# A change to a kernel

A Trainium2 kernel in Tile. Each change is traced through the code before it is run; then its result is given, and at the end why.

## The inputs

From the reference program:

~~~python
D_MODEL = 1024
BATCH = 1
SEQ = 256
DEPTH = 1
MEM_LEN = 256
D_CONV = D_MODEL
CONV_KERNEL = 31
D_SHORT = D_MODEL
SHORT_KERNEL = 3
D_POOL = D_MODEL
POOL_WINDOWS = (2, 4, 8, 16)
N_POOL_GROUPS = 4
POOL_GROUP = D_POOL // N_POOL_GROUPS
N_BRANCHES = 3
D_IN_PROJ = 2 * D_CONV + 3 * D_SHORT + D_POOL + N_BRANCHES * D_MODEL
N_XHEADS = 4
XHEAD_DIM = D_MODEL // N_XHEADS
N_EXPERTS = 32
TOP_K = 4
D_EXPERT = D_MODEL
SWIGLU_LIMIT = 7.0
SWIGLU_ALPHA = 1.702
EXPERT_BLOCK = 128
DEEPNORM_ALPHA = float((2 * DEPTH) ** 0.25)
DEEPNORM_BETA = float((8 * DEPTH) ** -0.25)
LN_EPS = 1e-5
DEPTH_2 = 2
HEAD_DIM = 64
N_SB_HEADS = 8
N_MOBA_HEADS = 8
N_ATT_HEADS = N_SB_HEADS + N_MOBA_HEADS
ATT_W = N_ATT_HEADS * HEAD_DIM
SB_QBLOCK = 128
MOBA_BLOCK = 256
MOBA_TOPK = 3
MOBA_QBLOCK = 32
N_RET_HEADS = 4
RET_DK = D_MODEL // N_RET_HEADS
RET_DV = 2 * RET_DK
RET_QK_W = N_RET_HEADS * RET_DK
RET_V_W = N_RET_HEADS * RET_DV
RET_CHUNK = 128
D_FF = -(-8 * D_MODEL // 768) * 256
def setup_inputs(seed=0):
    out = dict(first_inputs(seed))
    for name, value in second_inputs(seed + 1).items():
        if name != "x":
            out[name + "_2"] = value
    return out
def setup_inputs(seed=0):
    import zlib
    import numpy as np
    out = dict(_drawn_inputs(seed))
    spreads = {}
    factors = {'mem_ln_g': 4.962,
     'mem_ln_b': 2.891,
     'ln_a_b': 4.214,
     'b_a_out': 3.791,
     'b_gu': 8.0,
     'b_down': 8.0,
     'ret_gn_2': 2.883}
    for name, (base, spread) in spreads.items():
        noise = np.random.default_rng([zlib.crc32(name.encode()), seed]).standard_normal(out[name].shape)
        drawn = base * np.exp(spread * noise) if base else spread * noise
        out[name] = __import__('jax').numpy.asarray(drawn.astype(out[name].dtype))
    for name, factor in factors.items():
        out[name] = (out[name] * factor).astype(out[name].dtype)
    return out
~~~

## The kernel

This version passes the check below. Parts that the changes do not touch are left out, as marked.

~~~python
import math
from collections import deque
from contextlib import ExitStack
import numpy as np
import concourse.bass as bass
import concourse.tile as tile
from concourse import mybir
from concourse._compat import with_exitstack
F32 = mybir.dt.float32
F32R = mybir.dt.float32r
I32 = mybir.dt.int32
AF = mybir.ActivationFunctionType
# ... lines 13 to 15 left out
D = 1024
T = 256
NCH = 8
NE = 32
CAP = 64
DFF = 2816
NFF = DFF // 128
# ... lines 23 to 29 stand in the diff
QP = ()
HB = 3
PJ = (2, 2, 2, 3, 4, 4)
FIRST = 0
QKV = [('k', 0), ('q', 0), ('v', 0), ('k', 1), ('q', 1), ('v', 1)]
NB = 3
TP = 7
UTAP = 4
AHD = (0, 0, 0, 2)
AZ = 4
LAG = ((1, 1), (1, 1))
# ... lines 41 to 60 stand in the diff
    ("mem_ln_g", 8), ("mem_ln_b", 8), ("b_in", 72), ("conv_a_w", 31 * 8), ("conv_a_b", 8),
    ("ln_a_g", 8), ("ln_a_b", 8), ("b_a_out", 8), ("conv_b_w", 24), ("pool_scale", 8),
    ("ln1_g", 8), ("ln1_b", 8), ("ln2_g", 8), ("ln2_b", 8), ("ln3_g", 8), ("ln3_b", 8),
    ("ada_b_2", 96), ("norm_gains_2", 32), ("ret_gn_2", 16), ("final_norm_2", 8), ("c_2", 8),
# ... lines 65 to 74 left out
def _pack(slices):
    n = len(slices)
    while len(slices) % 16:
        slices.append(slices[-1])
# ... lines 79 to 90 left out
def host_layout(inp):
    A = {k: np.asarray(v) for k, v in inp.items()}
# ... lines 93 to 98 left out
    for n, w in VECS:
        v = A[n]
        if n == "conv_a_w":
# ... lines 102 to 109 left out
    sec = {"a1": 0, "a2": 1, "gb": 2, "gc": 3, "v": 4, "pool": 5, "ga": 6, "gb_": 7, "gc_": 8}
    def wi(s, j):
        return _slices(win, slice(sec[s] * 1024 + j * 256, sec[s] * 1024 + j * 256 + 256))
    sl = []
# ... lines 114 to 122 stand in the diff
        sl += wi("gc_", j)
    for j in range(4):
        sl += wi("gb_", j) + _slices(A["w_b_out"][0], _blk(j))
    for j in range(4):
        sl += wi("ga", j)
    for n, js in (("w_xk", (0, 4)), ("w_xv", (0, 4)), ("w_a_out", (0, 4)), ("w_mix_out", (0, 4)), ("w_xq", (0, 4)), ("w_xo", (0, 4))):
        for j in range(*js):
            sl += _slices(A[n][0], _blk(j))
    r["wpre"], _ = _pack(sl)
    ada = A["ada_w_2"].transpose(1, 0, 2).reshape(1024, 12288)
    r["wadb"] = np.ascontiguousarray(ada.T.reshape(24, 4, 128, 1024).transpose(0, 2, 1, 3))
    r["cb"] = np.ascontiguousarray(np.broadcast_to(A["c_2"], (128, 1024)))
# ... lines 135 to 137 left out
    sl = []
    for n, half in QKV:
        for j in range(2):
            sl += _slices({"k": wk, "q": wq, "v": wv}[n], _blk(2 * half + j))
    for rows in ((slice(512, 1024), slice(0, 512)) if FIRST else (slice(0, 512), slice(512, 1024))):
        for j in range(4):
            sl += _slices(A["att_w_o_2"][0][rows], _blk(j))
# ... lines 145 to 152 left out
    sl += ffn(0)
    ri = A["ret_w_in_2"][0]
    for h in range(4):
        for j in range(2):
            sl += _slices(ri, _blk(16 + 2 * h + j))
        sl += _slices(ri, _blk(h)) + _slices(ri, _blk(4 + h))
        for j in range(2):
            sl += _slices(ri, _blk(8 + 2 * h + j))
    for rows in (slice(0, 1536), slice(1536, 2048)):
        for j in range(4):
            sl += _slices(A["ret_w_o_2"][0][rows], _blk(j))
    sl += ffn(1)
    r["wpost"], _ = _pack(sl)
    r["rw"] = np.ascontiguousarray(A["router_w"][0].reshape(8, 128, NE).transpose(1, 0, 2))
    r["rb"] = np.ascontiguousarray(np.broadcast_to(A["router_b"][0][None], (128, NE)))
    r["wgu"] = np.ascontiguousarray(A["w_gu"][0].reshape(NE // 2, 2, NCH, 128, 2 * D).transpose(0, 2, 3, 1, 4))
# ... lines 169 to 180 left out
    cst.append(np.broadcast_to(ci.reshape(1, 64), (128, 64)))
# ... lines 182 to 193 left out
    caus = np.where(k[:, None] >= q[None, :], 0.0, NEG)
# ... lines 195 to 199 left out
    for h in range(4):
        lg = np.log1p(-(2.0 ** (-5.0 - h)))
        d = q[None, :] - k[:, None]
        d0 = np.where(d >= 0, np.exp(lg * np.maximum(d, 0)), 0.0)
# ... lines 204 to 207 left out
INS = ["xT", "memT", "cols", "wpre", "wadb", "cb", "wpost", "rw", "rb", "wgu", "wdn", "bgu", "bdn", "cst", "cst2", "cst3", "cst4", "dec"]
class Weights:
    GR = 4
    def __init__(self, B, dram, share):
        self.B, self.dram, self.share = B, dram, share
        self.i = self.j = 0
        self.ready = deque()
        self.ins = ()
# ... lines 216 to 219 left out
    def load(self, g, parts=None):
        if parts is None and (g in self.raw or g >= self.dram.shape[0]):
# ... lines 222 to 228 left out
    def split(self, eng=None):
        g, s = divmod(self.j, 16)
        self.load(g)
        nc = self.B.nc
        src = self.raw[g][:, s:s + self.GR, :]
        if self.aside and self.j // self.GR in self.aside:
            eng = nc.gpsimd
        if self.j in self.place:
            wh, wl = self.place.pop(self.j)
        else:
            wh = self.B.wp.tile([128, self.GR, 256], F32R, tag="wh", name="wh")
            wl = self.B.wp.tile([128, self.GR, 256], F32R, tag="wl", name="wl")
        self.ins = (nc.scalar.activation(wh, src, AF.Copy).ins,
                    (eng or nc.vector).tensor_tensor(wl, src, wh.bitcast(F32), op=ALU.subtract).ins)
        self.ready.append((wh, wl))
        self.j += self.GR
        if s + self.GR == 16:
            del self.raw[g]
    def prefetch(self, n, eng=None):
        while self.j < self.i + n * self.GR:
            self.split(eng)
    def next(self):
        k = self.i % self.GR
        if k == 0:
            if self.i == self.j:
                self.split()
            self.cur = self.ready.popleft()
        self.i += 1
        return self.cur[0][:, k, :], self.cur[1][:, k, :]
# ... lines 258 to 260 left out
def program(ctx: ExitStack, tc: tile.TileContext, A, out, stop=None):
# ... lines 262 to 265 left out
    V, S, G, PE = nc.vector, nc.scalar, nc.gpsimd, nc.tensor
    cp = ctx.enter_context(tc.tile_pool(name="cp", bufs=1))
    B.raw = ctx.enter_context(tc.tile_pool(name="raw", bufs=RB))
    tp = ctx.enter_context(tc.tile_pool(name="tp", bufs=TP))
    ps = ctx.enter_context(tc.tile_pool(name="ps", bufs=4, space=PSUM))
    def tmp(shape=(128, 256), tag="t", dt=F32, bufs=None):
        return tp.tile(list(shape), dt, tag=tag, name="tmp_" + tag, bufs=bufs)
    def psum(shape, tag="mm", bufs=None):
        return ps.tile(list(shape), F32, tag=tag, name="ps_" + tag, bufs=bufs)
    X0 = cp.tile([128, NCH, T], F32, name="X0")
# ... lines 276 to 291 left out
    def col(name, c, w=1):
        return cols[:, COL[name] + c:COL[name] + c + w]
    S.activation(tmp((128, 1), tag="junk", bufs=2), eps5, AF.Sigmoid)
# ... lines 295 to 299 left out
    bg = deque()
    def paced():
        es = ExitStack()
        for i in (*wst.ins, *also):
            es.enter_context(tc.issue_after(i))
        return es
# ... lines 306 to 313 left out
    spare = [lambda: None]
    class Part:
        def __init__(self, st, XH, XL, width):
            self.st, self.XH, self.XL, self.width = st, XH, XL, width
            self.pts = [psum([128, width]) for _ in range(2)]
            self.k = 0
        def run(self, n):
            for k in range(self.k, self.k + n):
                wh, wl = self.st.next()
# ... lines 323 to 328 left out
    def product(st, XH, XL, kcs, evac, taps=0, width=T, mid={}, rest=None, ahead=0):
        spare[0]()
        pts = [psum([128, width]) for _ in range(2)]
        n = len(kcs)
        with ExitStack() as es:
            for i, kc in enumerate(kcs):
                wh, wl = st.next()
                if i in mid:
                    es.enter_context(tc.issue_after(mid[i]()))
# ... lines 338 to 349 left out
        if rest is None:
            out()
        else:
            rest.append(out)
        pump(taps % 2)
    def product_tok(st, XH, XL, kcs, evac, taps=0):
        spare[0]()
        pts = [psum([128, 256]) for _ in range(2)]
        n = len(kcs)
        for i, kc in enumerate(kcs):
            wh, wl = st.next()
# ... lines 361 to 373 left out
    def columns(H, L, *vs):
        for k, v in enumerate(vs):
            split(H[:, :, T + k], L[:, :, T + k], v)
    def scaled(H, L, c, x, g):
        i = S.activation(H[:, c, :T], x, AF.Copy, scale=g)
        V.scalar_tensor_tensor(L[:, c, :T], x, g, H[:, c, :T].bitcast(F32), op0=ALU.mult, op1=ALU.subtract)
        return i.ins
# ... lines 381 to 384 left out
    def split(dst_h, dst_l, src):
        return (S.activation(dst_h, src, AF.Copy).ins,
                V.tensor_tensor(dst_l, src, dst_h.bitcast(F32), op=ALU.subtract).ins)
    def behind(*ins):
        es = ExitStack()
        for i in ins:
            es.enter_context(tc.issue_after(i))
        return es
    def spread(dst, v, E):
        for t in range(2):
            d = tmp((128, 128))
            if E is S:
                i = S.activation(d, ident, AF.Copy, scale=v[:, t:t + 1])
            else:
                i = E.tensor_scalar(d, ident, v[:, t:t + 1], None, op0=ALU.mult)
            j = PE.matmul(dst[:, t * 128:t * 128 + 128], ones, d, start=True, stop=True)
        return j.ins
    class Stat:
        def __init__(self, center):
            self.center = center
            self.n = 0
            self.ins = None
            self.t = tp.tile([128, 2, T], F32, tag="stat", name="stat", bufs=2)
            self.late = []
        def add(self, r):
            n = self.n
            self.n += 1
            sq = self.t[:, 0, :]
            q = sq if n == 0 else tmp(tag="sq", bufs=2) if n > 5 else tmp()
            self.ins = S.activation(q, r, AF.Square).ins
            if n > 5:
                self.late.append((q, r))
            elif n == 0:
                if self.center:
                    G.tensor_copy(self.t[:, 1, :], r)
            else:
                if self.center:
                    G.tensor_tensor(self.t[:, 1, :], self.t[:, 1, :], r, op=ALU.add)
                G.tensor_tensor(sq, sq, q, op=ALU.add)
        def finish(self, eps, bank=False):
            self.sums()
            self.roots(eps, bank)
            return self.nm
        def sums(self):
            with behind(self.ins):
                S.activation(tmp((128, 1), tag="junk", bufs=2), eps5, AF.Sqrt)
            self.e = e = psum([128, 2, 2], tag="st", bufs=2)
            for i in range(1 + self.center):
                for t in range(2):
                    w = slice(128 * t, 128 * t + 128)
                    xs = [self.t[:, i, w]] + [x[i][:, w] for x in self.late]
                    for n, x in enumerate(xs):
                        i_ = PE.matmul(e[:, i, t:t + 1], x, mean[:, 0:1], start=(n == 0), stop=(n == 2))
            return i_.ins
        def roots(self, eps, bank=False):
            e = self.e
            rs = tmp((128, 2), tag="rs", bufs=2)
            mu = None
            if self.center:
                nm, m2 = tmp((128, 2), tag="nm", bufs=2), tmp((128, 2), tag="m2", bufs=2)
                V.tensor_scalar(nm, e[:, 1], -1.0, None, op0=ALU.mult)
                V.tensor_tensor(m2, nm, nm, op=ALU.mult)
                V.tensor_tensor(rs, e[:, 0], m2, op=ALU.subtract)
                S.activation(rs, rs, AF.Sqrt, bias=eps)
                if bank:
                    both = psum([128, 2, T], tag="st", bufs=2)
                    mu = both[:, 0]
                    spread(mu, nm, S)
                else:
                    b = psum([128, T], tag="st", bufs=2)
                    spread(b, nm, V)
                    mu = tmp(tag="mu", bufs=1)
                    S.activation(mu, b, AF.Copy)
            else:
                S.activation(rs, e[:, 0], AF.Sqrt, bias=eps)
            V.reciprocal(rs, rs)
            b = both[:, 1] if bank else psum([128, T], tag="st", bufs=2)
            i_ = spread(b, rs, S)
            self.nm = mu, b
            return i_
    line = []
    def normal(src, dst, H, L, c, nm, g, b, func=None, bank=False):
        mu, rs = nm
        x = src[:, c, :]
        if c == 0:
            line.clear()
# ... lines 471 to 477 stand in the diff
            y = psum([128, T], tag="tp", bufs=2)
            S.activation(y, t, func, bias=b)
            line.append(split(H[:, c, :], L[:, c, :], y)[1])
            return
        if H is not None:
            S.activation(H[:, c, :], t, AF.Identity, bias=b)
            line.append(V.scalar_tensor_tensor(L[:, c, :], t, b, H[:, c, :].bitcast(F32), op0=ALU.add, op1=ALU.subtract).ins)
        if dst is not None:
            if H is None and c % 2:
                S.activation(dst[:, c, :], t, AF.Identity, bias=b)
            else:
                G.tensor_scalar(dst[:, c, :], t, b, None, op0=ALU.add)
# ... lines 490 to 492 left out
    ADA = cp.tile([128, 96], F32, name="ADA")
    late = deque([*range(6), 8, 9, 6, 7, 10, 11, 14, 15, 12, 13, 16, 17, 20, 21, 18, 19, 22, 23])
    vec = [None, 0, 0]
# ... lines 496 to 510 stand in the diff
    def vector_ada(n=1):
        for _ in range(n):
            if vec[0] is None:
                if not coming:
                    ada_load()
                if not coming:
                    return
                vec[:] = [coming[0][0], 0, coming.popleft()[1]]
# ... lines 519 to 533 stand in the diff
    rwx = cp.tile([128, NCH, 33], F32, name="rwx")
    rc = cp.tile([128, 2, NE], F32, name="rc")
    gain_ = cp.tile([128, 4, 8], F32, name="gain_")
    sc = cp.tile([128, NCH, 4], F32, name="sc")
    kc = cp.tile([128, 4], F32, name="kc")
    k12 = cp.tile([128, 2, NCH], F32, name="k12")
    mod = ADA.rearrange("p (l s c) -> p l s c", l=2, s=6)
    def gain(n):
        l, i = divmod(n, 2)
        V.scalar_tensor_tensor(gain_[:, n], mod[:, l, 1 + 3 * i], 1.0, col("norm_gains_2", 8 * n, 8), op0=ALU.add, op1=ALU.mult)
    def norm_constants():
        g, b = col("ln3_g", 0, 8), col("ln3_b", 0, 8)
        G.memset(sc[:, :, 0], 1.0 / D)
        V.scalar_tensor_tensor(sc[:, :, 1], g, 1.0 / D, g, op0=ALU.mult, op1=ALU.mult)
        V.scalar_tensor_tensor(sc[:, :, 2], g, 1.0 / D, b, op0=ALU.mult, op1=ALU.mult)
        V.scalar_tensor_tensor(sc[:, :, 3], b, 1.0 / D, b, op0=ALU.mult, op1=ALU.mult)
        p = psum([128, NCH, 4], tag="tp", bufs=2)
# ... lines 551 to 554 left out
        V.tensor_tensor(k12[:, 0], g, gain_[:, 0], op=ALU.mult)
        V.tensor_tensor(k12[:, 1], b, gain_[:, 0], op=ALU.mult)
    def router_constants():
        rw = tmp((128, NCH, NE))
        nc.sync.dma_start(rw, A["rw"])
# ... lines 560 to 568 stand in the diff
        for k in range(NCH):
# ... lines 570 to 575 stand in the diff
        B.wp = wp
        def pair(tag, dt=F32):
            t = pre.tile([128, 2, NCH, T], F32, tag=tag, name="pair" + tag)
            t = t if dt is F32 else t.bitcast(dt)
# ... lines 580 to 582 left out
        cvap = pre.tile([128, NCH * (T + 288)], F32, tag="B", name="cvap")
        CV = cvap[:, :NCH * T].rearrange("p (c t) -> p c t", c=NCH)
        ap_ = cvap[:, NCH * T:].rearrange("p (c t) -> p c t", c=NCH)
        XH, XL = pair("A", F32R)
        for h in range(2):
            s = slice(4 * h, 4 * h + 4)
            split(XH[:, s], XL[:, s], X0[:, s])
# ... lines 590 to 599 stand in the diff
                w = ap_[:, c, 2 + k:2 + k + T]
                t = tmp(tag="n", bufs=NB)
                S.activation(t, w, AF.Copy, scale=col("conv_a_w", c * 31 + k))
                if side:
                    G.tensor_tensor(side[0], side[0], t, op=ALU.add)
# ... lines 605 to 615 stand in the diff
            product(wst, XH, XL, R8, lambda m, p: a1.append(p), taps=TAPS[0])
            def glu(m, p, j=j):
                c = 2 * j + m
                sg = tmp()
                S.activation(sg, p, AF.Sigmoid, bias=col("b_in", 8 + c))
                V.scalar_tensor_tensor(ap_[:, c, 32:32 + T], a1[m], col("b_in", c), sg, op0=ALU.add, op1=ALU.mult)
            product(wst, XH, XL, R8, glu, taps=TAPS[0])
            conv_ops(2 * j)
            conv_ops(2 * j + 1)
        PH, PL = pair("C", F32R)
        pads = cp.tile([128, 3 * 544 + 516], F32, tag="z", name="pads")
# ... lines 627 to 634 stand in the diff
            for i in range(j + 1):
                sh = 1 << i
                d = wa[i % 2]
                G.tensor_tensor(d[:, :, 16:], src[:, :, 16:], src[:, :, 16 - sh:272 - sh], op=ALU.add)
# ... lines 639 to 643 left out
            G.tensor_tensor(hd, src[:, :, 16:32], cinv[:, 16 * j:16 * j + 16].unsqueeze(1).to_broadcast([128, 2, 16]), op=ALU.mult)
            G.tensor_tensor(pd[:, :, 0:16], hd, up[:, :, 16:32], op=ALU.subtract)
            split(PH[:, 2 * j:2 * j + 2], PL[:, 2 * j:2 * j + 2], pd)
        YH, YL = pair("D", F32R)
# ... lines 648 to 654 stand in the diff
                S.activation(t, p, AF.Identity, bias=col("b_in", 24 + 2 * j + m))
                gcs.append(t)
            product(wst, XH, XL, R8, gate_c, taps=TAPS[2])
            us = []
            def v_bc(m, p, j=j):
                c = 2 * j + m
                q = cvp[m]
                V.scalar_tensor_tensor(q[:, 2:], p, col("b_in", 32 + c), gcs[m], op0=ALU.add, op1=ALU.mult)
                u = tmp()
                S.activation(u, q[:, 0:T], AF.Copy, scale=col("conv_b_w", c * 3))
                for k in (1, 2):
                    V.scalar_tensor_tensor(u, q[:, k:k + T], col("conv_b_w", c * 3 + k), u, op0=ALU.mult, op1=ALU.add)
                us.append(u)
            product(wst, XH, XL, R8, v_bc, taps=TAPS[2])
            def gate_b(m, p, j=j):
                c = 2 * j + m
                y = tmp()
# ... lines 672 to 677 stand in the diff
                c = 2 * g + m
                S.activation(M[:, c, :], p, AF.Copy, scale=col("pool_scale", c))
            product(wst, PH, PL, [2 * g, 2 * g + 1], pw, taps=TAPS[3])
        for j in range(4):
            def gcm(m, p, j=j):
                c = 2 * j + m
                sg = tmp()
# ... lines 685 to 690 stand in the diff
        for c in range(NCH):
            st.add(MT[:, c, :])
        for j in range(4):
            gs = []
            def gate(m, p, j=j):
                sg = tmp()
                S.activation(sg, p, AF.Sigmoid, bias=col("b_in", 56 + 2 * j + m))
                gs.append(sg)
# ... lines 699 to 705 left out
        nm = st.finish(eps5, True)
        MH, ML = pair("C", F32R)
        for c in range(NCH):
            normal(MT, None, MH, ML, c, nm, col("mem_ln_g", c), col("mem_ln_b", c), bank=True)
        SG, KT = pair("D")
        for j in range(4):
            def ga(m, p, j=j):
                S.activation(SG[:, 2 * j + m, :], p, AF.Sigmoid, bias=col("b_in", 48 + 2 * j + m))
            product(wst, XH, XL, R8, ga, taps=TAPS[7])
        def keys(j):
            def kk(m, p):
                S.activation(KT[:, 2 * j + m, :], p, AF.Copy)
            product(wst, MH, ML, R8, kk, taps=TAPS[8])
        def vals(j):
            def vv(t, p):
                S.activation(VT[:, j, t, :], p, AF.Copy)
            product_tok(wst, MH, ML, R8, vv, taps=TAPS[8])
        VT = cvap[:, NCH * T:2 * NCH * T].rearrange("p (j t n) -> p j t n", j=4, t=2)
# ... lines 724 to 741 stand in the diff
        QH, QL = pair("C", F32R)
        for j in range(4):
            def ya(m, p, j=j):
                c = 2 * j + m
                t = tmp()
                V.scalar_tensor_tensor(t, p, col("b_a_out", c), SG[:, c, :], op0=ALU.add, op1=ALU.mult)
                x = tmp()
# ... lines 749 to 759 stand in the diff
        columns(H1, L1, col("ln1_g", 0, 8), col("ln1_b", 0, 8))
        QT = SG
        st = Stat(True)
        for j in range(4):
            def ev(m, p, j=j):
                c = 2 * j + m
                V.scalar_tensor_tensor(X1[:, c, :], X0[:, c, :], ALPHA, p, op0=ALU.mult, op1=ALU.add)
                st.add(X1[:, c, :])
                st.ins = scaled(H1, L1, c, X1[:, c, :], col("ln1_g", c))
            product(wst, QH, QL, R8, ev)
        rb1 = tmp(tag="rb", bufs=1)
        st1 = st
        def roots1():
            r = st1.roots(eps5)
            S.activation(rb1, st1.nm[1], AF.Copy)
            return r
        if stop == "x1":
            return debug(X0)
        probs, turned, exp_ins = {}, {}, []
        def scores(h):
            sp = psum([128, 2, T], tag="tp", bufs=2)
# ... lines 781 to 788 left out
            for t in range(2):
                exp_ins[:] = [S.activation(e[:, t, :], sp[:, t, :], AF.Exp, bias=mx[:, t:t + 1], scale=1.0 / 16.0, accum_out=sm[:, t:t + 1]).ins]
            V.reciprocal(sm, sm)
            for t in range(2):
                E = V if t else G
                E.tensor_scalar(e[:, t, :], e[:, t, :], sm[:, t:t + 1], None, op0=ALU.mult)
# ... lines 795 to 804 left out
        def heads_out(h):
            pts = turned.pop(h)
            for m in range(2):
# ... lines 808 to 811 left out
                S.activation(OH[:, c, :], op, AF.Copy)
                V.tensor_tensor(OL[:, c, :], op, OH[:, c, :].bitcast(F32), op=ALU.subtract)
        moec = pre.tile([128, D], F32, tag="cb", name="moec")
# ... lines 815 to 826 left out
        for j in range(4):
            def qq(m, p, j=j):
                a = aside(p, 2)
                t = tmp()
                V.scalar_tensor_tensor(t, st1.nm[0], a[:, 0:1], p[:, :T], op0=ALU.mult, op1=ALU.add)
                V.tensor_tensor(t, t, rb1, op=ALU.mult)
                S.activation(QT[:, 2 * j + m, :], t, AF.Identity, bias=a[:, 1:2])
            product(wst, H1, L1, R8, qq, taps=6, width=T + 2, mid=mids.get(j, {}), rest=held if j == 0 else None)
            for c in range(3 * j - 3, min(NCH, 3 * j)):
                if c >= 0:
                    bg.append(lambda c=c: normal(X1, X0, None, None, c, (st1.nm[0], rb1), col("ln1_g", c), col("ln1_b", c)))
            for i, f in enumerate(steps):
                if 0 <= j - i:
                    bg.append(lambda f=f, h=j - i: f(h))
        pump(1000)
        with tc.issue_after(exp_ins[0]):
            S.activation(tmp((128, 1), tag="junk", bufs=2), eps5, AF.Sqrt)
        bg.append(lambda: heads_out(2))
        bg.append(lambda: turn_probs(3))
        bg.append(lambda: heads_out(3))
        x2t = single().rearrange("p (t a) n -> p t (a n)", t=2)
        lp = [psum([128, 33], tag="st", bufs=2) for _ in range(2)]
        ssq = tp.tile([128, T], F32, tag="sq", name="ssq", bufs=2)
        for j in range(4):
            def ev(m, p, j=j):
                c = 2 * j + m
                V.scalar_tensor_tensor(X0[:, c, :], X0[:, c, :], ALPHA, p, op0=ALU.mult, op1=ALU.add)
                if c == 0:
                    S.activation(ssq, X0[:, c, :], AF.Square)
                elif c < 6:
                    q = tmp()
                    S.activation(q, X0[:, c, :], AF.Square)
# ... lines 859 to 862 left out
            if j == 3:
                late_sq = tmp((128, 2, T), tag="pd2", bufs=1)
                for m in range(2):
                    S.activation(late_sq[:, m], X0[:, 6 + m, :], AF.Square)
            for m in range(2):
                c = 2 * j + m
                for t in range(2):
                    w = slice(t * 128, t * 128 + 128)
                    PE.matmul(lp[t], X0[:, c, w], rwx[:, c], start=(c == 0), stop=(c == 7))
            if j == 3:
                es = psum([128, 2], tag="tp", bufs=2)
                for t in range(2):
                    w = slice(t * 128, t * 128 + 128)
                    PE.matmul(es[:, t:t + 1], ssq[:, w], mean[:, 0:1], start=True, stop=False)
                    for m in range(2):
                        es_ins = PE.matmul(es[:, t:t + 1], late_sq[:, m, w], mean[:, 0:1], start=False, stop=(m == 1)).ins
            with tc.issue_after(es_ins) if j == 3 else ExitStack():
                p = psum([128, 2, 2, 128], tag="tp", bufs=2)
                for m in range(2):
                    for t in range(2):
                        PE.transpose(p[:, t, m], X0[:, 2 * j + m, t * 128:t * 128 + 128], ident)
                S.activation(x2t[:, :, 256 * j:256 * j + 256], p.rearrange("p t m n -> p t (m n)"), AF.Copy)
# ... lines 885 to 888 left out
        V.tensor_tensor(m2, nmu, nmu, op=ALU.mult)
        V.tensor_tensor(m2, es, m2, op=ALU.subtract)
        S.activation(sd, m2, AF.Sqrt, bias=eps5)
        V.reciprocal(sd, sd)
        L = cp.tile([128, 2, NE], F32, name="L")
# ... lines 894 to 898 left out
        V.tensor_tensor(nb, nmu, sd, op=ALU.mult)
        S.activation(x2t[:, 0], x2t[:, 0], AF.Identity, scale=sd[:, 0:1], bias=nb[:, 0:1])
        G.tensor_scalar(x2t[:, 1], x2t[:, 1], nmu[:, 1:2], sd[:, 1:2], op0=ALU.add, op1=ALU.mult)
    sums = {}
    def stats(c):
        if c == 0:
# ... lines 905 to 912 left out
            columns(*sums["u"], k12[:, 0], k12[:, 1], mod[:, 0, 0], mod[:, 0, 0])
        q = tmp()
        if c in QP:
            G.tensor_tensor(q, X0[:, c, :], X0[:, c, :], op=ALU.mult)
        else:
            sums["ins"] = S.activation(q, X0[:, c, :], AF.Square).ins
        scaled(*sums["u"], c, X0[:, c, :], k12[:, 0, c:c + 1])
        for k, x, w in (("a", X0[:, c, :], 3), ("q", q, 2)):
# ... lines 921 to 923 left out
    def begin(n):
        if not lead:
            w = B.raw.tile([128, 2, 8, 256], F32, tag="raw", name="wfirst").bitcast(F32R)
            post_w.place.update({4 * g: (w[:, 0, 4 * g:4 * g + 4], w[:, 1, 4 * g:4 * g + 4]) for g in range(2)})
            post_w.prefetch(2)
            lead.append(Part(post_w, *sums["u"], T + 4))
# ... lines 930 to 938 stand in the diff
    if stop == "x3":
        return debug(X0)
    wst = post_w
    wst.aside = ASIDE
    with tc.tile_pool(name="wp2", bufs=3, reuse_waits="tile") as wp, tc.tile_pool(name="post", bufs=1, reuse_waits="tile") as post:
        B.wp = wp
        nones = post.tile([128, 128], F32, name="nones")
        G.memset(nones, -1.0)
        HH = cp.tile([128, NCH, T], F32R, tag="z", name="HH")
        HL = post.tile([128, NCH, T], F32R, name="HL")
        first = deque()
        def project_h(evac, taps=0, into=None):
            if first:
                U, w, fix, mid = first.popleft()
# ... lines 953 to 958 left out
                if lead:
                    pts = lead.pop().pts
                    held.append(lambda: [out(m, pts[m]) for m in range(2)])
                    return
                product(wst, *U, R8, out, taps=taps if k > (UB - 2 if w == 2 else UB3 - 3) else max(taps, UTAP if w == 2 else UT), width=T + w, mid=mid, rest=held if k == UB - 1 and w == 2 else None)
                if chains and k == UB3 - CH:
                    chains.popleft()()
                if not first:
                    pump(1000)
                    bg.extend(backs)
                    backs.clear()
            else:
                product(wst, HH, HL, R8, evac, taps=taps)
        chains = deque()
        held = []
        def modulated(st, n):
            l, i = divmod(n, 2)
            columns(*st.U, mod[:, l, 3 * i], mod[:, l, 3 * i])
            rb = tmp(tag="rb", bufs=1)
            def roots():
                r = st.roots(eps6)
                S.activation(rb, st.nm[1], AF.Copy)
                return r
            def fix(p, y=None):
                a = aside(p, 1)
                t = tmp()
                y = tmp() if y is None else y
                i = V.tensor_tensor(t, p[:, :T], rb, op=ALU.mult).ins
                also[:] = [i, S.activation(y, t, AF.Identity, bias=a[:, 0:1]).ins]
# ... lines 988 to 994 stand in the diff
                chain()
                also.clear()
                return r
            for k in range(UB):
                first.append((st.U, 2, fix, {0: {6: st.sums}, 1: {2: roots_then}}.get(k, {})))
        def gated_add(n, XH, XL, kcs, part=False, taps=0):
# ... lines 1001 to 1006 left out
            for j in range(4):
                def ev(m, p, j=j):
                    c = 2 * j + m
                    V.scalar_tensor_tensor(X0[:, c, :], p, mod[:, l, 2 + 3 * i, c:c + 1], X0[:, c, :], op0=ALU.mult, op1=ALU.add)
                    if not part:
                        st.add(X0[:, c, :])
                    if U:
                        st.ins = scaled(*U, c, X0[:, c, :], gain_[:, n + 1, c:c + 1])
                product(wst, XH, XL, kcs, ev, taps=taps, ahead=AHD[j] if U else 0)
            return st
        def rotary(pts, cos, sin, dst):
            a, b, d, e = (tmp() for _ in range(4))
# ... lines 1019 to 1024 left out
        def ffn(st, n):
            modulated(st, n)
            with tc.tile_pool(name="ffn", bufs=1, reuse_waits="tile") as fp:
                FH = fp.tile([128, NFF, T], F32R, name="FH")
                FL = fp.tile([128, NFF, T], F32R, name="FL")
                for j in range(NFF // 2):
                    sgs = []
                    def gt(m, p):
                        sg = tmp()
                        S.activation(sg, p, AF.Silu)
                        sgs.append(sg)
                    project_h(gt)
                    def upp(m, p, j=j):
# ... lines 1038 to 1040 left out
                        split(FH[:, c, :], FL[:, c, :], x)
                    project_h(upp)
                return gated_add(n, FH, FL, list(range(NFF)))
        with behind(sums["ins"]):
            table = S.activation(tmp((128, 1), tag="junk", bufs=2), eps5, AF.Sqrt).ins
# ... lines 1046 to 1050 left out
        u = [tmp((128, 2), tag="u", bufs=8) for _ in range(6)]
        V.tensor_scalar(nmu3, s1, -1.0, None, op0=ALU.mult)
        V.tensor_tensor(u[0], s1, s1, op=ALU.mult)
        V.tensor_tensor(u[1], s2, u[0], op=ALU.subtract)
        S.activation(u[1], u[1], AF.Sqrt, bias=eps5)
        V.tensor_tensor(u[2], s4, nmu3, op=ALU.mult)
        V.scalar_tensor_tensor(u[2], u[2], 2.0, s3, op0=ALU.mult, op1=ALU.add)
# ... lines 1058 to 1060 left out
        V.tensor_tensor(u[2], u[2], rs3, op=ALU.mult)
        V.scalar_tensor_tensor(u[2], u[3], 2.0, u[2], op0=ALU.mult, op1=ALU.add)
        V.tensor_tensor(u[4], u[2], rs3, op=ALU.mult)
        root = S.activation(u[4], u[4], AF.Sqrt, bias=kc[:, 3:4]).ins
# ... lines 1065 to 1071 stand in the diff
            S.activation(nmb, nmc, AF.Copy)
            spread(rrc, rr3, V)
            i = spread(rmc, rm3, S)
# ... lines 1075 to 1086 stand in the diff
                G.tensor_tensor(y, t, w, op=ALU.add)
                also[:] = [i, j]
                return y
            V.tensor_tensor(t, t, rrc, op=ALU.mult)
            i = V.scalar_tensor_tensor(t, rmc, a[:, 1:2], t, op0=ALU.mult, op1=ALU.add).ins
# ... lines 1092 to 1107 stand in the diff
                    G.tensor_tensor(x, x, rsb, op=ALU.mult)
                    S.activation(x, x, AF.Identity, scale=col("ln3_g", c), bias=col("ln3_b", c))
                else:
                    V.scalar_tensor_tensor(x, x, col("ln3_g", c), rsb, op0=ALU.mult, op1=ALU.mult)
                    G.tensor_scalar(x, x, col("ln3_b", c), None, op0=ALU.add)
            for c in range(NCH):
                bg.append(lambda c=c: h0(c))
# ... lines 1115 to 1117 left out
            i = scale3()
            held.pop()()
            return i
        chains.append(chain3)
# ... lines 1122 to 1136 stand in the diff
            cm, sm_, caus3, strict = c2[:, 0:256], c2[:, 256:512], c2[:, 512:896], c2[:, 896:1024]
            ntri = c2[:, 1024:1152]
            OH = at.tile([128, NCH, T], F32R, name="OH")
# ... lines 1140 to 1142 left out
            def values(c, aT, VT, base):
# ... lines 1144 to 1150 left out
                S.activation(OH[:, c, :], p, AF.Copy)
# ... lines 1152 to 1158 left out
            def project(n, half, taps):
                KT, QT, VT = qkv[half]
                if n != "v":
                    dst = {"k": KT, "q": QT}[n]
                    for j in range(2):
                        into = None
                        if half == 0:
                            def ev(m, p, dst=dst, j=j):
                                S.activation(dst[:, 2 * j + m, :], p, AF.Copy, scale=0.125 if dst is QT else 1.0)
                            if dst is KT:
                                def into(m, j=j):
                                    return KT[:, 2 * j + m, :]
                        else:
                            got = []
                            def ev(m, p, dst=dst, j=j, got=got):
                                got.append(p)
# ... lines 1175 to 1178 left out
                for j in range(2):
                    def vv(t, p, j=j):
                        S.activation(VT[:, t, 256 * j:256 * j + 256], p, AF.Copy)
                    product_tok(wst, HH, HL, R8, vv, taps=taps)
            state, aT = {}, {}
            last_exp = [None]
            def sb_scores(h):
                c, x = divmod(h, 2)
                KT, QT, _ = qkv[0]
                row = slice(64 * x, 64 * x + 64)
                z = psum([128, 384], tag="tp", bufs=2)
# ... lines 1190 to 1193 left out
                S.activation(az, az, AF.Exp, scale=-1.0)
                S.activation(az, az, AF.Ln, bias=1.0)
# ... lines 1196 to 1211 left out
            def mb_scores(h):
                g, r = divmod(h, 4)
                KT, QT, _ = qkv[1]
                row = slice(32 * r, 32 * r + 32)
                sp_ = psum([128, 384], tag="tp", bufs=2)
# ... lines 1217 to 1223 left out
                for q in range(2):
                    w = slice(128 * q, 128 + 256 * q)
                    V.tensor_tensor_reduce(s[:, w], sp_[:, w], caus3[:, w], 0.125, 8.0 * NEG, op0=ALU.add, op1=ALU.max, accum_out=mx[:, q:q + 1])
                V.tensor_scalar(mx, mx, -1.0, None, op0=ALU.mult)
                for q in range(2):
                    w = slice(128 * q, 128 + 256 * q)
                    last_exp[0] = S.activation(s[:, w], s[:, w], AF.Exp, bias=mx[:, q:q + 1], accum_out=sm[:, q:q + 1])
# ... lines 1231 to 1243 left out
            def schedule(first, second, half):
                lag, late = LAG[half]
                for n in range(8 + lag + late):
                    if n < 8:
                        bg.append(lambda n=n: first(n))
                    if 0 <= n - lag < 8:
                        bg.append(lambda n=n: second(n - lag))
                    c, x = divmod(n - lag - late, 2)
                    if x == 1 and c >= 0:
                        bg.append(lambda c=c: values(4 * half + c, [aT.pop(2 * c), aT.pop(2 * c + 1)], qkv[half][2], 128 * c))
            pace[0] = True
            heads = {1: (mb_scores, mb_turn), 0: (sb_scores, sb_after)}
            for i, (n, half) in enumerate(QKV):
                if i == HB:
                    schedule(*heads[FIRST], FIRST)
                project(n, half, PJ[i])
            pump(1000)
            if FIRST:
                with tc.issue_after(last_exp[0].ins):
                    S.preload_act_table_set("natural_log_exp_and_others")
            schedule(*heads[1 - FIRST], 1 - FIRST)
            pump(PP)
            gated_add(0, OH, OL, list(range(4 * FIRST, 4 * FIRST + 4)), part=True, taps=PT)
# ... lines 1267 to 1269 left out
            st = gated_add(0, OH, OL, list(range(4 - 4 * FIRST, 8 - 4 * FIRST)))
        if stop == "y0":
            return debug(X0)
        st = ffn(st, 1)
        if stop == "f0":
            return debug(X0)
        modulated(st, 2)
        with tc.tile_pool(name="ret", bufs=1, reuse_waits="tile") as rt:
# ... lines 1278 to 1282 left out
            def retain(h, QR, KR, vt, sg):
# ... lines 1284 to 1289 left out
                def inner():
                    ip = psum([128, 384], tag="tp", bufs=2)
# ... lines 1292 to 1352 left out
        st = ffn(st, 3)
        nm = st.finish(eps6)
# ... lines 1355 to 1358 left out
def experts(tc, A, B, pre, mo, tmp, psum, X0, consts, Stat, normal, col, eps5, L, x2t, nmu, sd, bgu, es_ins, stats, spread, norm_constants, begin):
    nc = tc.nc
    V, S, G, PE = nc.vector, nc.scalar, nc.gpsimd, nc.tensor
# ... lines 1362 to 1368 left out
    def raw(shape, name):
# ... lines 1370 to 1375 left out
        if tag:
            return pre.tile(shape, F32, tag=tag, name=name)
# ... lines 1378 to 1417 left out
    V.tensor_tensor(eq, L, fourth, op=ALU.is_equal)
    V.tensor_tensor(gt, L, fourth, op=ALU.is_gt)
# ... lines 1420 to 1422 left out
    V.tensor_reduce(cnt, gt, axis=AX.X, op=ALU.add)
# ... lines 1424 to 1429 left out
    V.tensor_tensor(mask, mask, gt, op=ALU.add)
# ... lines 1431 to 1444 left out
        V.tensor_tensor(ex, ex, mask, op=ALU.mult)
    V.tensor_reduce(sm, ex, axis=AX.X, op=ALU.add)
# ... lines 1447 to 1483 left out
    acc = X0
    def residual():
# ... lines 1486 to 1488 left out
        mu = tmp(tag="mu", bufs=1)
# ... lines 1490 to 1530 left out
    def overflow_of(work, e, x):
        pc, gc = tmp((128, 2, 1), tag="mx"), tmp((128, 2, 1), tag="sm")
# ... lines 1533 to 1650 left out
~~~

## The check

Each version is built for the chip and then run in the instruction-level simulator with its race detector on. The run must end, and the outputs must be finite and agree with the reference within bounds. A version can fail by a data race, a semaphore race, a deadlock, NaN or inf, wrong values, a read of memory that it has not written, or a refusal by the build. The simulator fills memory that was never written with NaN and refuses most reads of bytes that still belong to an earlier tile. Tile gives a tile its slot at its first write; tiles of one tag take their slots in the order in which the code first writes them, while other ready work may be reordered; a deadlock over slots is found when the kernel is built. The race detector takes semaphore waits and drains, with what follows from them, as order. Queue order serves between TensorE's matmuls and transposes, except in the row-tile case below; on another engine it does not order a compute instruction's write after an earlier compute instruction's read, whatever the distance. It also counts as data races, when nothing orders them, two engines on one PSUM bank and 32-partition quadrant, reads included; two matmuls from different row tiles of one tiling mode into one bank and quadrant; and two Pool instructions in which different Q7 cores both read or both write the same 16 partitions, the cores being counted from each operand's start partition. A wait on an engine's compute instruction covers its earlier compute instructions. Most reads of SBUF or PSUM bytes last written under another tensor's name are refused, padding included.

## Change 1, to the kernel above

~~~diff
--- before.py
+++ after.py
@@ -23,7 +23,6 @@
 ALPHA = float(2.0 ** 0.25)
 NEG = -1e30
 BK = 1
-F3 = 1
 WD = 15
 SK = 7
 BG = (2, 2, 4)
@@ -41,20 +40,18 @@
 PP = 4
 PT = 9
 KH = 7
-DUE = '0001111111111111111'
+DUE = '00000001111111111111'
 UT = 6
 CH = 2
 RB = 5
 SCR = 256
 PAT = (None, 'A', None, 'D', 'B', None, None, 'C', None)
-POOLED = (0, 2)
-AHEAD = (1, 0)
-EARLY = '00000111111122222222'
+LEFT = (18, 0)
+EARLY = '11111111' + '1111' + '0000' + '0000' + '2222' + '1111' + '0000' + '0000'
 UB3 = 4
 K3 = 4
-GA = (1, 3, 5, 7)
-GB = ()
-ASIDE = (3, 5, 7, 9)
+ASIDE = (2, 3, 4, 5, 6, 7, 8, 9, 10, 11)
+SILU = 5
 TAPS = (6, 6, 6, 3, 8, 7, 7, 8, 8)
 UB = 4
 VECS = [
@@ -114,9 +111,7 @@
     for j in range(4):
         sl += wi("a1", j) + wi("a2", j)
     for j in range(4):
-        sl += wi("pool", j)
-    for j in range(4):
-        sl += wi("gc", j) + wi("v", j) + wi("gb", j)
+        sl += wi("pool", j) + wi("gc", j) + wi("v", j) + wi("gb", j)
     for g in range(4):
         sl += _slices(A["pool_w"][0, g], slice(0, 256))
     for j in range(4):
@@ -471,7 +466,7 @@
         if mu is not None:
             E = G if c % 3 == 2 and not bank else V
             E.tensor_tensor(x, x, mu, op=ALU.add)
-        t = tmp(tag="n", bufs=NB)
+        t = psum([128, T], tag="tp", bufs=2) if bank and mu is None else tmp(tag="n", bufs=NB)
         with behind(*line[-2:-1]):
             V.scalar_tensor_tensor(t, x, g, rs, op0=ALU.mult, op1=ALU.mult)
         if func is not None:
@@ -496,15 +491,14 @@
     coming = deque()
     cbs = []
     where = [0]
-    def silu_c(pool, after=None):
+    def silu_c(pool):
         cb = pool.tile([128, D], F32, tag="cb", name="cb")
         nc.sync.dma_start(cb, A["cb"])
-        with paced() if after is None else behind(after):
-            i = S.activation(cb, cb, AF.Silu).ins
+        with paced():
+            S.activation(cb, cb, AF.Silu)
         cbs[:] = [cb]
-        return i
     def ada_load():
-        if late:
+        if len(late) > LEFT[where[0]]:
             w, g = B.raw.tile([128, 4, D], F32, tag="raw", name="wadb"), late.popleft()
             nc.sync.dma_start(w, A["wadb"][g])
             coming.append((w, g))
@@ -519,15 +513,11 @@
             w, i, g = vec
             k = 4 * g + i
             with paced():
-                if i < POOLED[where[0]]:
-                    G.tensor_tensor(w[:, i, :], w[:, i, :], cbs[0], op=ALU.mult)
-                    S.activation(w[:, i, :], w[:, i, :], AF.Copy, accum_out=ADA[:, k:k + 1])
-                else:
-                    V.tensor_tensor_reduce(w[:, i, :], w[:, i, :], cbs[0], 1.0, 0.0, op0=ALU.mult, op1=ALU.add, accum_out=ADA[:, k:k + 1])
+                V.tensor_tensor_reduce(w[:, i, :], w[:, i, :], cbs[0], 1.0, 0.0, op0=ALU.mult, op1=ALU.add, accum_out=ADA[:, k:k + 1])
                 if i == 3:
                     V.tensor_tensor(ADA[:, k - 3:k + 1], ADA[:, k - 3:k + 1], col("ada_b_2", k - 3, 4), op=ALU.add)
             vec[1] += 1
-            if i == 2 and AHEAD[where[0]] and len(late) > 18:
+            if i == 2:
                 ada_load()
             if i == 3:
                 vec[0] = None
@@ -560,9 +550,11 @@
         nc.sync.dma_start(rc[:, 1], A["rb"])
         rwb = tmp((128, NCH, NE))
         G.memset(rwx[:, :, NE:], 1.0 / D)
+        yield
         for k in range(NCH):
             G.tensor_scalar(rwx[:, k, :NE], rw[:, k], col("ln2_g", k), None, op0=ALU.mult)
             G.tensor_scalar(rwb[:, k], rw[:, k], col("ln2_b", k), None, op0=ALU.mult)
+        yield
         p = psum([128, 2, NE], tag="tp", bufs=2)
         for k in range(NCH):
             PE.matmul(p[:, 0], ones, rwx[:, k, :NE], start=(k == 0), stop=(k == NCH - 1))
@@ -570,6 +562,7 @@
             PE.matmul(p[:, 1], ones, rwb[:, k], start=(k == 0), stop=(k == NCH - 1))
         V.tensor_tensor(rc[:, 1], p[:, 1], rc[:, 1], op=ALU.add)
         V.tensor_copy(rc[:, 0], p[:, 0])
+        yield
     mid = ctx.enter_context(ExitStack())
     pre = mid.enter_context(tc.tile_pool(name="pre", bufs=1, reuse_waits="tile"))
     with tc.tile_pool(name="wp", bufs=3, reuse_waits="tile") as wp:
@@ -590,10 +583,14 @@
         nc.sync.dma_start(cst, A["cst"])
         for c in range(NCH):
             G.memset(ap_[:, c, 0:32], 0.0)
+        accs = {}
         def conv_ops(c):
-            acc = CV[:, c, :]
+            def acc():
+                if c // 2 not in accs:
+                    accs[c // 2] = psum([128, 2, T], tag="tp", bufs=2)
+                return accs[c // 2][:, c % 2, :]
             def first():
-                S.activation(acc, ap_[:, c, 2:2 + T], AF.Identity, bias=col("conv_a_b", c), scale=col("conv_a_w", c * 31))
+                S.activation(acc(), ap_[:, c, 2:2 + T], AF.Identity, bias=col("conv_a_b", c), scale=col("conv_a_w", c * 31))
             bg.append(first)
             side = []
             def other(k):
@@ -605,11 +602,11 @@
                 else:
                     side.append(t)
             def tap(k):
-                V.scalar_tensor_tensor(acc, ap_[:, c, 2 + k:2 + k + T], col("conv_a_w", c * 31 + k), acc, op0=ALU.mult, op1=ALU.add)
+                V.scalar_tensor_tensor(acc(), ap_[:, c, 2 + k:2 + k + T], col("conv_a_w", c * 31 + k), acc(), op0=ALU.mult, op1=ALU.add)
             for k in range(1, 31):
                 bg.append(lambda k=k, f=other if k % 3 == 2 else tap: f(k))
-            bg.append(lambda: G.tensor_tensor(acc, acc, side[0], op=ALU.add))
-            bg.append(lambda: cst_.add(acc))
+            bg.append(lambda: V.tensor_tensor(CV[:, c, :], acc(), side[0], op=ALU.add))
+            bg.append(lambda: cst_.add(CV[:, c, :]))
         cst_ = Stat(True)
         for j in range(4):
             a1 = []
@@ -627,8 +624,8 @@
         up, *wa = (pads[:, 544 * i:544 * i + 544].rearrange("p (m t) -> p m t", m=2) for i in range(3))
         for t in (up, *wa):
             G.memset(t[:, :, 0:16], 0.0)
-        for j in range(4):
-            def pool_in(m, p, j=j):
+        def pooling(j):
+            def pool_in(m, p):
                 S.activation(up[:, m, 16:], p, AF.Identity, bias=col("b_in", 40 + 2 * j + m))
             product(wst, XH, XL, R8, pool_in, taps=TAPS[1])
             src = up
@@ -648,7 +645,7 @@
         cvp = [pads[:, 1632 + 258 * i:1890 + 258 * i] for i in range(2)]
         for t in cvp:
             G.memset(t[:, 0:2], 0.0)
-        for j in range(4):
+        def gated(j):
             gcs = []
             def gate_c(m, p, j=j):
                 t = tmp()
@@ -672,6 +669,9 @@
                 V.scalar_tensor_tensor(y, p, col("b_in", 16 + c), us[m], op0=ALU.add, op1=ALU.mult)
                 split(YH[:, c, :], YL[:, c, :], y)
             product(wst, XH, XL, R8, gate_b, taps=TAPS[2])
+        for j in range(4):
+            pooling(j)
+            gated(j)
         M = single()
         for g in range(4):
             def pw(m, p, g=g):
@@ -685,6 +685,12 @@
                 S.activation(sg, p, AF.Sigmoid, bias=col("b_in", 64 + c))
                 G.tensor_tensor(M[:, c, :], M[:, c, :], sg, op=ALU.mult)
             product(wst, XH, XL, R8, gcm, taps=TAPS[4])
+        silu_c(pre)
+        early_due = deque(int(x) for x in EARLY)
+        def early():
+            vector_ada(early_due.popleft())
+        ada_load()
+        spare[0] = early
         MT = B.raw.tile([128, NCH, T], F32, tag="raw", name="MT")
         nc.scalar.dma_start(MT, A["memT"])
         st = Stat(True)
@@ -724,18 +730,11 @@
         for j in range(4):
             keys(j)
         pump(1000)
-        silu_c(pre)
-        early_due = deque(int(x) for x in EARLY)
-        def early():
-            n = early_due.popleft()
-            if len(early_due) == 15:
-                ada_load()
-            vector_ada(n)
-        spare[0] = early
         pace[0] = False
         nm = cst_.finish(eps5, True)
         for j in range(4):
             vals(j)
+        routing = router_constants()
         AH, AL = pair("A", F32R)
         for c in range(NCH):
             normal(CV, None, AH, AL, c, nm, col("ln_a_g", c), col("ln_a_b", c), func=AF.Silu, bank=True)
@@ -749,11 +748,12 @@
                 G.tensor_tensor(x, M[:, c, :], t, op=ALU.add)
                 split(QH[:, c, :], QL[:, c, :], x)
             product(wst, AH, AL, R8, ya)
+            if j < 3:
+                next(routing)
         if stop == "m":
             for c in range(NCH):
                 V.tensor_tensor(M[:, c], QH[:, c].bitcast(F32), QL[:, c].bitcast(F32), op=ALU.add)
             return debug(M)
-        router_constants()
         X1 = CV
         H1 = cp.tile([128, NCH, T + 2], F32R, tag="z", name="H1")
         L1 = pre.tile([128, NCH, T + 2], F32R, tag="A", name="L1")
@@ -930,9 +930,7 @@
         lead[0].run(n)
     post_w = Weights(B, A["wpost"], 0)
     spare[0] = lambda: None
-    while vec[0]:
-        vector_ada()
-    assert len(late) == 18 and not coming
+    assert not vec[0] and not coming
     with tc.tile_pool(name="moe", bufs=1, reuse_waits="tile") as mo:
         experts(tc, A, B, pre, mo, tmp, psum, X0, (ident, tri, iota, ones, mean), Stat, normal, col, eps5, L, x2t, nmu, sd, bgu, es_ins, stats, spread, norm_constants, begin)
     mid.close()
@@ -988,7 +986,7 @@
                 return y
             def chain():
                 for c in range(NCH):
-                    bg.append(lambda c=c: normal(X0, None, HH, HL, c, (None, rb), gain_[:, n, c:c + 1], mod[:, l, 3 * i, c:c + 1]))
+                    bg.append(lambda c=c: normal(X0, None, HH, HL, c, (None, st.nm[1]), gain_[:, n, c:c + 1], mod[:, l, 3 * i, c:c + 1], bank=True))
             def roots_then():
                 r = roots()
                 held.pop()()
@@ -1065,7 +1063,7 @@
         V.reciprocal(rm3, u[4])
         V.tensor_tensor(rr3, rm3, rs3, op=ALU.mult)
         nmb = tmp(tag="mu", bufs=1)
-        nmc, rrc, rmc, rsc = (psum([128, T], tag=t, bufs=2) for t in ("tp", "st", "st", "tp"))
+        nmc, rrc, rmc, rsc = (b[:, i] for b in (psum([128, 2, T], tag="st", bufs=2) for _ in range(2)) for i in range(2))
         rsb = tmp(tag="sq", bufs=2)
         def scale3():
             spread(nmc, nmu3, S)
@@ -1075,12 +1073,14 @@
             i = spread(rsc, rs3, G)
             S.activation(rsb, rsc, AF.Copy)
             return i
+        n3 = [0]
         def fix3(p, y=None):
             a = aside(p, 3)
             t = tmp()
             y = tmp() if y is None else y
             V.scalar_tensor_tensor(t, nmb, a[:, 0:1], p[:, :T], op0=ALU.mult, op1=ALU.add)
-            if F3:
+            n3[0] += 1
+            if n3[0] % 2:
                 i = V.tensor_tensor(t, t, rrc, op=ALU.mult).ins
                 w = tmp()
                 j = S.activation(w, rmc, AF.Identity, scale=a[:, 1:2], bias=a[:, 2:3]).ins
@@ -1092,16 +1092,17 @@
             also[:] = [i, S.activation(y, t, AF.Identity, bias=a[:, 2:3]).ins]
             return y
         def chain3():
+            pairs = {}
             def h0(c):
                 a = X0[:, c, :]
-                E = G if c in GA else V
-                E.tensor_tensor(a, a, nmb, op=ALU.add)
-                w, v = (tmp(tag="n", bufs=NB) for _ in range(2))
+                V.tensor_tensor(a, a, nmc, op=ALU.add)
+                if c % 2 == 0:
+                    pairs[0] = psum([128, 2, T], tag="tp", bufs=2)
+                w, v = pairs[0][:, c % 2], tmp(tag="n", bufs=NB)
                 S.activation(w, rmc, AF.Identity, scale=k12[:, 1, c:c + 1], bias=mod[:, 0, 0, c:c + 1])
                 V.scalar_tensor_tensor(v, a, k12[:, 0, c:c + 1], rrc, op0=ALU.mult, op1=ALU.mult)
-                E = G if c in GB else V
-                E.tensor_tensor(v, v, w, op=ALU.add)
-                split(HH[:, c, :], HL[:, c, :], v)
+                V.tensor_tensor(w, v, w, op=ALU.add)
+                split(HH[:, c, :], HL[:, c, :], w)
             def back(c):
                 x = X0[:, c, :]
                 if BK:
@@ -1122,15 +1123,21 @@
         for k in range(UB3):
             first.append((sums["u"], 4, fix3, {1: {K3: now}}.get(k, {})))
         due = deque(int(x) for x in DUE)
+        cbp = post.tile([128, D], F32, name="cbp")
+        nc.sync.dma_start(cbp, A["cb"])
+        calls = [0]
         def later():
+            if calls[0] == SILU:
+                with paced():
+                    i = S.activation(cbp, cbp, AF.Silu).ins
+                cbs[:] = [cbp]
+                with tc.issue_after(i):
+                    S.preload_act_table_set("natural_log_exp_and_others")
+                ada_load()
+            calls[0] += 1
             vector_ada(due.popleft() if due else 1)
         spare[0] = later
         where[0] = 1
-        if FIRST:
-            silu_c(post, root)
-        else:
-            with tc.issue_after(silu_c(post, root)):
-                S.preload_act_table_set("natural_log_exp_and_others")
         with tc.tile_pool(name="att", bufs=1, reuse_waits="tile") as at:
             c2 = at.tile([128, A["cst2"].shape[1]], F32, name="cst2")
             nc.scalar.dma_start(c2, A["cst2"])
~~~

### Trace

1. Hunks in order.
 - Constants: `F3`, `POOLED`, `AHEAD`, `GA` and `GB` go. `DUE`, `EARLY` and `ASIDE` change, and `LEFT` and `SILU` are new.
 - `wpre`: sections reordered to pool, gc, v, gb per j.
 - `normal`: `t` goes to PSUM tag "tp" when `bank and mu is None`.
 - `silu_c`, `ada_load`, `vector_ada`: limit `LEFT`, all products on Vector, always a load at `i == 2`.
 - `router_constants` becomes a generator.
 - Conv accumulators move to PSUM "tp".
 - `pooling(j)` and `gated(j)` are interleaved.
 - The early ADA work starts before `MT`.
 - The flush of `vec` before `experts` goes.
 - `chain` reads `st.nm[1]`.
 - `nmc, rrc, rmc, rsc` share two "st" banks.
 - `fix3` alternates, and `h0` works in "tp".
 - `cbp` and `later` replace the Silu of `silu_c(post, root)`.

2. Weight order. The host writes pool, gc, v, gb for each j. The code runs `pool_in`, `gate_c`, `v_bc`, `gate_b`. They agree. `up` and `wa` use columns 0 to 1631 of `pads` and `cvp` uses 1632 to 2147, so interleaving does not overwrite the zero margins.

3. Early ADA. `late` holds 24 groups, and `LEFT[0] = 18` permits 6 loads, which is 24 quarter steps. `EARLY` has 36 digits summing to 8+4+0+0+8+4+0+0 = 24. Calls after the assignment: the gate and gb/w_b_out products 8 (by the host order, since 699 to 705 are left out), ga 4, keys 4, vals 4, ya 4, ev 4, qq 4, last ev 4, giving 36. At step 24 `vec[0]` becomes None. Its `i == 2` load was refused because `len(late)` is 18. `assert not vec[0] and not coming` holds.

4. Raw slots, `RB = 5`. While the gates run, `MT`, the current ADA tile and the next one are live: three. Two remain for weights. How far `Weights.load` looks ahead is in left-out lines, so this stays a risk, neither shown nor excluded.

5. Conv in PSUM. `bg` is first in, first out. Channels 0 and 1 share bank one of "tp", 2 and 3 the next, and 4 and 5 need the first again, whose last reader `V.tensor_tensor(CV[:, c, :], acc(), side[0])` is earlier in the program. One pair is live at a time. Every Vector operation there has one PSUM tensor input, and Pool touches only `side` and `CV`. Scalar's `first` for channel 1 and Vector's work on channel 0 share a bank inside one tensor, a pair that Tile's bank tracking serializes.

6. `router_constants`. Three `next` calls (j = 0, 1, 2) reach the three yields, so the last segment writes `rc` in full. `rw` and `rwb` hold two of seven "t" slots while `ya` uses `t` and `x`. Enough slots remain. Its PSUM groups run one after the other in one bank.

7. `normal` with PSUM `t`. `scalar_tensor_tensor(t, x, g, rs)` has `x` in SBUF and `rs` in PSUM. The `L` write reads `t` from PSUM and `H` from SBUF. Does `st.nm[1]` outlive its "st" slot? The normals are drained at the latest by the `pump(1000)` once `first` is empty, before the next Stat. The printed lines show no third "st" tile in between.

8. `h0`, `fix3`. `nmc` and `rrc` share a bank and `rmc` and `rsc` another. A later `start=True` clears written-bits only, and each group in `spread` is one complete matmul, so no partial sum is lost. The Trainium skill's PSUM page says that such a flag clears bits, not data. In `h0`, `V.tensor_tensor(w, v, w)` has one PSUM input. The even branch of `fix3` has `rmc` in PSUM and `t` in SBUF. Both are legal.

9. Late ADA: who writes the columns before they are read? `k = 4 * g + i`, so group g gives ADA columns 4g to 4g+3. After the first six, `late` runs 8, 9, 6, 7, 10, 11, and so on. `gain(1)` needs `mod[:, 0, 4]`, columns 32 to 39, groups 8 and 9: 8 steps. `modulated(st, 1)` at once runs `columns(*st.U, mod[:, l, 3 * i], ...)` with l = 0, i = 1, so columns 24 to 31, groups 6 and 7: 16 steps in all.

10. Calls of `later`. The first `project_h` takes `lead.pop()` and returns without `product`, so it makes no call. k0 gives 1, q0 2, v0 2, k1 2, q1 2, v1 2: 11. The part `gated_add` adds 4 (15) and the full one 4 (19). The old `DUE` had 19 digits, 3 zeros and 16 ones: exactly the 16 steps needed.

11. New `DUE`: 7 zeros, 13 ones. `cbp` passes Silu at call index 5, and the first step is at index 7, so `cbs` is ready. After 15 calls 8 steps are done and groups 8 and 9 are complete, enough for a `gain(1)` placed after the part product. After 19 calls, indices 7 to 18 give 12 steps: groups 8, 9 and 6. Group 7, columns 28 to 31, has had no step. It starts only at the next product, inside the FFN.

12. Could something else fill them? `bg` never queues `vector_ada`, no memset of ADA is printed, and `EARLY` covers only groups 0 to 5. Lines 1001 to 1006 and 1267 to 1269 are left out and could hold a flush; no printed line shows one. Even with a twentieth call there would be 13 steps, short of 16. So on the printed lines `columns` reads `ADA[:, 28:32]` unwritten, in program order, on every schedule. The first FFN's shift columns then carry NaN fill.

13. Later needs: `gated_add(1)` needs 32 steps, and 12 + 22 = 34 are available. That closes. `cbp` is 4 KiB, as was the old `cb` in `post`, so space is unchanged there.

14. Weighing. The PSUM moves, generator and early counts close. The raw-slot demand of step 4 is possible only. The shortfall in step 11 is certain unless an unseen line flushes the ADA work. The forecast is a read of never-written ADA columns at `modulated(st, 1)`, which could also be reported as NaN.

Verdict before the run: it reads memory that it has not written, or goes out of bounds (chance of passing: 36 in 100).

### Result

The version read memory that it had not written, or went out of bounds.

~~~text
RuntimeError: Attempt to read data for sbuf tensor ADA_88 (id: 15) accessed memory that's partially uninitialized
~~~

## Trying a fix

Step 11 found this fault. `ADA_88` is the tile `ADA`; "partially uninitialized" fits missing group 7, columns 28 to 31. `DUE` must supply 16 steps in 19 calls, none before `SILU`; restoring the old eight by call 11 also covers a likely left-out `gain(1)`.

~~~diff
--- before.py
+++ after.py
@@ -41,5 +41,5 @@
 PT = 9
 KH = 7
-DUE = '00000001111111111111'
+DUE = '00000002222111111111'
 UT = 6
 CH = 2
~~~

Indices 7 to 10 give 8 steps and indices 11 to 18 give 8 more. That is 16 before `modulated(st, 1)`, with the old running totals after calls 11, 15 and 19. Silu at index 5 still comes first. Two steps per call bring the raw loads closer together, with at most two ADA tiles live, so a slot deadlock seems unlikely. The greater doubt is a second fault in the FFN or retention part that the stopped run never reached. Chance of passing: 72 in 100.

The patched version passed the check.

The pass confirms the shortfall in `DUE`, and the doubts about a slot deadlock and a second fault are closed for the build and simulator; the patched version was not run on a chip. The patch cures the fault, since group 7 is computed before its read. It keeps all seven leading zeros but doubles four calls. That `gain(1)` needs eight steps by call 11 was a guess at left-out lines. The message names the tile but neither the columns nor the reader; group 7 and `modulated(st, 1)` come from the count over the printed lines.

## Why change 1 failed

A background step must be done by the call before its first reader. The rule comes from the code: `product` and `product_tok` call `spare[0]()`, here `later`, and one digit of `DUE` sets the quarter steps of that call. Before the change, three zeros and sixteen ones met the need exactly, so nothing was left to spare.

By the code a chip would be harmed too: it would take whatever those SBUF bytes held as shift values (not run).

The trace in hindsight. The forecast was right. Steps 9 to 11 decided it, and their counts hold. Step 5 says "Pool touches only `side` and `CV`". False: in `other` Pool also reads `t`, and in `Stat.add` it also writes `self.t` and reads `q`; none of these is in PSUM, so its conclusion stands. Step 13 stops too early in closing the later needs: `modulated(st, 2)` reads columns 48 to 55, groups 12 and 13, which takes 40 steps, and 12 + 22 + 4 gives only 38. The failing string was short there too, although the run ended before it; the patched version has 42. Step 4 on raw slots and the flush doubt in step 12 rested on left-out lines. The result settles the second, since a flush would have filled the columns. The patched version shares the code of step 4 and passes, so that doubt is closed for the build and simulator. The call count in step 3 leaned on left-out lines 699 to 705 through the weight order.

To carry over. When a change alters a schedule of background steps such as `DUE`, count the calls up to each reader and compare the steps done with the columns that reader needs, in the order of the work queue. A longer string, or a sum that looks near enough, does not show that the work is done in time.
